# A change to a kernel

A Trainium2 kernel in raw Bass. Each change is traced through the code before it is run; then its result is given, and at the end why.

## The inputs

From the reference program:

~~~python
D_MODEL = 1024
BATCH = 1
SEQ = 256
DEPTH = 2
N_META = 16
GRID_W = 64
BLOCK = 128
FRONT_PAD = BLOCK - N_META
EPS = 1e-6
D_FF = 4 * D_MODEL
A_HEADS = 4
A_DK = 128
A_DV = 128
A_CHUNK = 64
A_CONV = 5
A_QKW = A_HEADS * A_DK
A_VW = A_HEADS * A_DV
B_HEADS = 8
B_KV = 2
B_HD = 64
B_WIN = 128
B_QW = B_HEADS * B_HD
B_KVW = B_KV * B_HD
C_HEADS = 8
C_KV = 2
C_HD = 128
C_QW = C_HEADS * C_HD
C_KVW = C_KV * C_HD
ROPE_THETA = 10000.0
MIX_AB = A_VW + B_QW
AB_SIZES = (A_QKW, A_QKW, A_VW, A_VW, 2 * A_HEADS, 2 * A_HEADS, B_QW, B_KVW, B_KVW)
IN_AB = sum(AB_SIZES)
IN_C = C_QW + 2 * C_KVW
N_MEM = 256
NEG_INF = -1e30
HEAD_DIM = 64
ROPE_DIM = HEAD_DIM // 4
ROPE_THETA_2 = 500000.0
A_HEADS_2 = 8
A_WIDTH = A_HEADS_2 * HEAD_DIM
MOBA_BLOCK = 256
MOBA_TOPK = 3
MOBA_QCHUNK = 32
B_GROUPS = 8
B_WIDTH = B_GROUPS * HEAD_DIM
GMLP_CHUNK = 128
GLA_HEADS = 4
GLA_DK = (D_MODEL // 2) // GLA_HEADS
GLA_DV = D_MODEL // GLA_HEADS
GLA_LOWRANK = 16
GLA_TAU = 16.0
GLA_CHUNK = 64
def setup_inputs(seed=0):
    out = dict(first_inputs(seed))
    for name, value in second_inputs(seed + 1).items():
        if name != "x":
            out[name + "_2"] = value
    return out
def setup_inputs(seed=0):
    import zlib
    import numpy as np
    out = dict(_drawn_inputs(seed))
    spreads = {}
    factors = {'attn_norm_g': 3.498,
     'a_out_norm_g': 5.881,
     'b_q_norm_g': 8.0,
     'b_k_norm_g': 8.0,
     'b_sink': 8.0,
     'c_q_norm_g': 8.0,
     'c_k_norm_g': 8.0,
     'norm_mix_2': 3.08,
     'norm_mem_q_2': 8.0,
     'norm_mem_kv_2': 8.0,
     'norm_ffn_2': 3.991,
     'ev_q_gain_2': 8.0,
     'ev_k_gain_2': 8.0,
     'ev_b_s_2': 8.0,
     'ev_ln_g_2': 8.0,
     'ev_ln_b_2': 8.0,
     'od_b_g_2': 8.0,
     'od_o_gain_2': 7.978,
     'xa_q_gain_2': 8.0,
     'xa_k_gain_2': 8.0}
    for name, (base, spread) in spreads.items():
        noise = np.random.default_rng([zlib.crc32(name.encode()), seed]).standard_normal(out[name].shape)
        drawn = base * np.exp(spread * noise) if base else spread * noise
        out[name] = jnp.asarray(drawn.astype(out[name].dtype))
    for name, factor in factors.items():
        out[name] = (out[name] * factor).astype(out[name].dtype)
    return out
~~~

## The kernel

This version passes the check below. Parts that the changes do not touch are left out, as marked.

~~~python
from contextlib import ExitStack
import numpy as np
import concourse.bass as bass
from concourse import mybir
F32, F32R, I32 = mybir.dt.float32, mybir.dt.float32r, mybir.dt.int32
ALU, ACT, AX = mybir.AluOpType, mybir.ActivationFunctionType, mybir.AxisListType
P = 128
D = 1024
KD = D // P
NMETA, SEQ, GRID_W = 16, 256, 64
T = NMETA + SEQ
REAL = slice(NMETA, T)
# ... lines 13 to 151 left out
def program(nc, w, out):
# ... lines 153 to 155 left out
    with ExitStack() as ctx:
# ... lines 157 to 178 left out
        mx = sb("mx", [P, 14304])
# ... lines 180 to 302 left out
        dve_step, act_step, pool_step, out_sent = sem("dve_step"), sem("act_step"), sem("pool_step"), sem("out_sent")
        M = {n: sem(n) for n in (
            "ab_turned ab_turn_read conv_given conv_done delta_tanh d_blocks d_copied d_cum d_cum_read d_diff d_dm d_egr d_first d_gate_exp d_gates d_gk d_kdec "
            "d_kn d_kq d_ln d_n d_nn d_o1 d_o d_o_read d_qe d_rows d_s d_s_kept d_s_read d_tiles d_turned d_v d_vnew d_w d_w_copied d_wk "
# ... lines 307 to 346 left out
        WINDOW_PAIRS, GATE_TILE = 8, 12
        WINDOW_UNITS = WINDOW_PAIRS + 1
# ... lines 349 to 367 left out
            return conv_four[:, slot, j - 1] if given_taps(c) == 5 else conv_pair[:, slot]
        KEYS, QUERIES, VALUE_HEADS = 0, 1, 2
        delta_sq = {KEYS: area(work, 0, 4, T), QUERIES: area(mx, 9952 + 12 * T, 4, T)}
        delta_r = {KEYS: area(work, 4 * T, 4, T), QUERIES: area(mx, 9952 + 4 * T, 4, T)}
        delta_heads = {KEYS: qkv[:, 4:8], QUERIES: qkv[:, 0:4], VALUE_HEADS: qkv[:, 8:12]}
        delta_tanh = {KEYS: area(work, 4 * T, 4, T), QUERIES: area(work, 4 * T, 4, T), VALUE_HEADS: area(mx, 9952, 4, T)}
        SILU_TURN = {QUERIES: 1, KEYS: 2, VALUE_HEADS: 3}
        PREPARED = CHAINS[0:2] + FIRST + CHAINS[2:]
        CHAIN_BANKS = dict(zip(CHAINS, ((tile_bank[0], tile_bank[1]), (tile_bank[2], tile_bank[3]), (b4, b6), (b5, b7))))
        KEY_BANKS = {2: tile_bank[1], 1: tile_bank[3]}
        EARLY_PARTS = 4
        def part_bank(t):
            return b6 if t < EARLY_PARTS else tile_bank[t % 4]
        KEY_DECAYS, QUERY_DECAYS = ((0, 0), (2, 1), (1, 0), (1, 1)), ((0, 1), (1, 0), (1, 1), (2, 0))
        KEY_NORMS = ((1, 0), (1, 1), (2, 0), (0, 1))
        VALUES = ((0, 0), (2, 1), (1, 0), (1, 1), (2, 0), (0, 1))
        TOP = 6
        def prepared(chain):
            return PREPARED.index(chain) + 1
        def made(chain):
            return CHAINS.index(chain) + 1
        def products_order(chain):
            return FIRST.index(chain) + 1 if chain in FIRST else CHAINS.index(chain) + 3
        def chain_at(level, chain):
            return 4 * (level - 1) + CHAINS.index(chain) + 1
        def tokens_of(chain):
            s, e = TILES[chain[0]]
            return s, e, e - s
        def heads_of(n):
            return [slice(h * n, (h + 1) * n) for h in range(A_HEADS)]
        def first_bank(d, what):
            at_ = 64 * (3 * d + what % 3)
            return b7[:, at_:at_ + 64]
        def row_bank(chain):
            return first_bank(chain[1], 0) if chain[0] == 0 else CHAIN_BANKS[chain][0][:]
        def key_bank(chain):
            return first_bank(chain[1], 1) if chain[0] == 0 else KEY_BANKS[chain[0]][:]
        def query_bank(chain):
            return first_bank(chain[1], 2) if chain[0] == 0 else CHAIN_BANKS[chain][0][:]
        def chain_place(chain):
            at_ = 0
            for c, (s, e) in enumerate(TILES):
                for d in range(2):
                    if (c, d) == chain:
                        return at_, 4 * (e - s)
                    at_ += 4 * (e - s)
        def inverse(chain):
            at_, n = chain_place(chain)
            return inner[:, 2176 + at_:2176 + at_ + n]
        def inner_product(chain):
            at_, n = chain_place(chain)
            return inner[:, at_:at_ + n]
        def decayed_queries(c, d):
            s, e = TILES[c]
            return (qe_f, qe_b)[d][:, 4 * s:4 * e]
        def last_token(chain):
            return (tokens_of(chain)[2] - 1) * (1 - chain[1])
        def off_blocks(d, b):
            low, high = slice(0, b), slice(b, 2 * b)
            for at_ in range(0, P, 2 * b):
                rows, cols = (low, high) if d == 0 else (high, low)
                yield slice(at_ + rows.start, at_ + rows.stop), slice(at_ + cols.start, at_ + cols.stop)
        def tiles():
            return [slice(s, s + TILE) for s in range(0, P, TILE)]
        def columns(h, cols):
            return slice(h * P + cols.start, h * P + cols.stop)
        def half_of(chain):
            return slice(64 * chain[1], 64 * chain[1] + 64)
        V_BANKS = {(0, 0): tile_bank[1], (2, 1): tile_bank[0], (1, 0): tile_bank[3], (1, 1): b5, (2, 0): tile_bank[0], (0, 1): b4}
        WK_BANKS = {(1, 0): tile_bank[2], (1, 1): b4, (2, 0): b6, (0, 1): b7}
# ... lines 438 to 444 stand in the diff
            return ws_rows[:, g // 4, g % 4 * P:(g % 4 + 1) * P]
        def first_of(name):
            return phases[name].first
        block = ctx.enter_context(nc.Block())
        @block.sync
        def _(sp):
            sp.dma_start(ident, w["shape_tables"][:, 0:P]).then_inc(ident_in, 16)
            sp.dma_start(meta_rows[0:NMETA], w["meta_tokens"]).then_inc(x_in, 16)
            sp.dma_start(x_rows, w["x"][0].rearrange("(m p) d -> p m d", p=P)).then_inc(x_in, 16)
            def rows(target, at, n, source):
                sp.dma_start(target[at:at + n], source).then_inc(rows_in, 16)
            def late_parameters():
                R = LATE_ROWS
                rows(late_rows, R["conv"], 60, w["conv_w_a"].rearrange("o j (t p) -> (o j t) p", p=P))
                for name, key in (("a_out", "a_out_norm_g"), ("c_q", "c_q_norm_g"), ("c_k", "c_k_norm_g")):
                    rows(late_rows, R[name], 1, w[key])
                for name, key in (("b_q", "b_q_norm_g"), ("b_k", "b_k_norm_g"), ("ev_q", "ev_q_gain_2"), ("ev_k", "ev_k_gain_2")):
                    for half in range(2):
                        rows(late_rows[:, 64 * half:64 * half + 64], R[name], 1, w[key])
                for name, key in (("xa_q", "xa_q_gain_2"), ("xa_k", "xa_k_gain_2")):
                    rows(late_rows, R[name], 4, w[key].rearrange("l (r p) -> (l r) p", p=P))
                rows(late_rows, R["od_o"], 8, w["od_o_gain_2"].rearrange("o h (r p) -> (o h r) p", p=P))
                rows(late_rows, R["od_b"], 4, w["od_b_g_2"].rearrange("o (r p) -> (o r) p", p=P))
            def load(b, loads, g=None):
                if b == phases["ab_qkvz"].first:
                    for half, (into, width, source) in enumerate(loads):
                        sp.wait_ge(low_split, 4 * (b - 2) + 2 * half + 2)
                        sp.dma_start(raw[:, b % 2, :, into:into + width], source)\
                            .then_inc(raw_in[b % 2] if half else first_half_in, 16)
                    return
                if b >= 2:
                    sp.wait_ge(low_split, looped(4 * (b - 1), 4 * LOOP_BLOCKS, g))
                for into, width, source in loads:
                    chunks = source.shape[1]
                    slot = raw[:, b % 2]
                    if wide[b]:
                        target = slot.rearrange("p (k two) n -> p k (two n)", two=2)[:, 0:chunks]
                    else:
                        target = slot[:, 0:chunks, into:into + width]
                    sp.dma_start(target, source).then_inc(raw_in[b % 2], 16)
            for name, ph in phases.items():
                if ph.up is not None:
                    load(ph.first, ph.blocks[0])
                    with sp.Fori(0, (N_UNITS - 2) // LOOP_UNITS) as g:
                        load(ph.first + 1, [(0, BLOCK, ph.up[2 * g + 1])], g)
                        load(ph.first + 2, [(None, 0, ph.down[2 * g])], g)
                        load(ph.first + 3, [(0, BLOCK, ph.up[2 * g + 2])], g)
                        load(ph.first + 4, [(None, 0, ph.down[2 * g + 1])], g)
                    for i in range(ph.n - 3, ph.n):
                        load(ph.first + i, ph.blocks[i])
                else:
                    for i, loads in enumerate(ph.blocks):
                        load(ph.first + i, loads)
                        if ph.first + i == 0:
                            sp.dma_start(cst[:, P:cw], w["shape_tables"][:, P:cw]).then_inc(cst_in, 16)
                            late_parameters()
        @block.tensor
        def _(pe):
            op = [0]
            def split_ready(b, q, g=None):
                pe.wait_ge(low_split, looped(4 * b + q + 1, 4 * LOOP_BLOCKS, g))
            def transposed_tile(q, x, ts, bank, ready=None):
                n = ts.stop - ts.start
                for k in range(KD):
                    if ready is not None:
                        pe.wait_ge(operand_split, ready[k])
                    for i, (wx, ux) in enumerate(((w_hi, 0), (w_hi, 1), (w_lo, 0))):
                        mm = pe.matmul(bank[:, 0:n], wx[:, q, k * P:(k + 1) * P], x[ux][:, k, ts],
                                       start=k == 0 and i == 0, stop=k == KD - 1 and i == 2)
                return mm
# ... lines 515 to 606 left out
            at = [WINDOW_UNITS]
# ... lines 608 to 1092 left out
            head_norms([(1, T, blk64)] * 5, between=lambda i: kvb_tile(i) if i < 3 else qkvz_tile(i - 3))
            pe.wait_ge(tile_read, tile_at[b + 1])
            for m, (s, e) in enumerate(TILES):
                if m == 0:
                    pe.transpose(b6[0:2 * NMETA, 0:P], v_meta, ident)
                else:
                    pe.transpose(b6[0:e - s, m * P:(m + 1) * P], hn_t[:, 0, s:e], ident)
                mm = pe.transpose(b7[0:e - s, m * 16:(m + 1) * 16], hn_t[0:16, 1, s:e], ident[0:16, 0:16])
            mm.then_inc(M["ab_turned"], 1)
            pe.wait_ge(hn_scaled, hn[0])
            pe.wait_ge(M["kv_dup"], 1)
            window_split = op[0]
            def window_scores(k):
                if k >= 1:
                    pe.wait_ge(at_biased, k)
                if k < WINDOW_PAIRS:
                    m, j = pair_of(k)
                    for i in range(2):
                        mm = pe.matmul((b4, b5)[i][:, 0:T], qb[pair_heads(i), j, slice(*TILES[m])], kdup[pair_heads(i), j // 2],
                                       start=True, stop=True)
                else:
                    pe.wait_ge(M["q_meta"], 1)
                    for g in range(2):
                        mm = pe.matmul(b4[pair_heads(g), 0:T], q_meta[64:128, 4 * g:4 * g + 4], kdup[64:128, g],
                                       start=True, stop=True)
                mm.then_inc(at_scored, 1)
            def window_turn(k):
                pe.wait_ge(at_prob, k + 1)
                if k >= 1:
                    pe.wait_ge(at_copied, k)
                probs = win_s[:, k % 2]
                if k < WINDOW_PAIRS:
                    for i in range(2):
                        for c, keys in enumerate(head_blocks(i)):
                            pe.transpose(b6[:, (2 * i + c) * P:(2 * i + c + 1) * P], probs[:, keys], ident)
                    mm = pe.transpose(tile_bank[3][0:2 * NMETA, 0:P], probs[:, META_BLOCK], ident)
                else:
                    for c, (s, e) in enumerate(TILES):
                        mm = pe.transpose(b6[0:e - s, c * P:(c + 1) * P], probs[:, 1 + s:1 + e], ident)
                mm.then_inc(at_turned, 1)
            def window_values(k):
                pe.wait_ge(at_copied, k + 1)
                pe.wait_ge(operand_split, window_split + k)
                if k < WINDOW_PAIRS:
                    g = pair_of(k)[1] // 2
                    pe.matmul(b7[:, 0:P], win_vm[0:2 * NMETA, g], win_pt[0:2 * NMETA, 4], start=True, stop=False)
                    for c in range(2):
                        for i in range(2):
                            mm = pe.matmul(b7[pair_heads(i), 0:P], vb[:, 1 + c, pair_heads(g)], win_pt[:, 2 * i + c],
                                           start=False, stop=c == 1)
                else:
                    for g, odd in ((0, 0), (0, 1), (1, 0), (1, 1)):
                        for c, (s, e) in enumerate(TILES):
                            by_head = win_pt[0:e - s, c].rearrange("p (h q) -> p h q", q=NMETA)
                            mm = pe.matmul(b7[pair_heads(odd), 32 * g:32 * g + 32].rearrange("p (h q) -> p h q", q=NMETA),
                                           vb[0:e - s, c, pair_heads(g)], by_head[:, 4 * g + odd:4 * g + 4:2], start=c == 0,
                                           stop=c == 2)
                mm.then_inc(at_summed, 1)
            def delta_sum(which):
                if which == KEYS:
                    pe.wait_ge(tile_read, tile_at[first_of("ab_out")])
                    pe.wait_ge(at_biased, WINDOW_PAIRS)
                else:
                    pe.wait_ge(M["d_ln"], 1)
                pe.wait_ge(M["d_sq"], 2)
                for h in range(A_HEADS):
                    mm = pe.matmul(delta_sums(h), ones, delta_sq[which][:, h], start=True, stop=True)
                mm.then_inc(M["d_qsum"], 1)
            turn_list = list(delta_turns())
            def delta_turn(i, m, source):
# ... lines 1163 to 1170 stand in the diff
                for h in range(A_HEADS):
                    mm = pe.transpose(tile_bank[i % 4][0:e - s, h * P:(h + 1) * P], qkv[:, source + h, s:e], ident)
                mm.then_inc(M["d_turned"], 1)
            def delta_decays():
                pe.wait_ge(M["d_gates"], 1)
                for c, (s, e) in enumerate(TILES):
                    n = e - s
                    for d in range(2):
                        mm = pe.matmul(tile_bank[3][0:n, 8 * c + 4 * d:8 * c + 4 * d + 4], table(("tri_f", "tri_b")[d])[0:n, 0:n],
                                       decay[0:n, c, 4 * d:4 * d + 4], start=True, stop=True)
                mm.then_inc(M["d_cum"], 1)
            for k in range(WINDOW_UNITS + 1):
                if k < 7:
                    window_scores(k)
                    qkvz_tile(2 * k + 2)
                if k == 6:
                    window_scores(7)
                if k == 0:
                    pe.wait_ge(M["ab_turn_read"], 1)
                if k == 1:
                    pe.wait_ge(at_copied, 1)
                    delta_decays()
                if k >= 1:
                    window_values(k - 1)
                if k < 6:
                    qkvz_tile(2 * k + 3)
                if k == 1:
                    pe.wait_ge(M["d_cum_read"], 1)
                if k < WINDOW_UNITS:
                    window_turn(k)
                if k == 6:
                    window_scores(8)
                    qkvz_tile(15)
                if k == 7:
                    delta_sum(KEYS)
                if k == 8:
                    delta_sum(QUERIES)
            for i, (m, source) in enumerate(turn_list):
                delta_turn(i, m, source)
            op[0] += WINDOW_UNITS
            window_ready = op[0]
            gated_delta()
            head_norms([(1, T, ones)] * 4, between=lambda i: window_part(EARLY_PARTS + i))
            op[0] += 4
            block_wide(first_of("ab_out") + 1, 0, 4, full, op[0] - 4)
            mlp_relu("mlp0", full)
            ready = chunks_ready()
            def memory_turns(lo, hi):
                for k in range(lo, hi):
                    turn_rows((b4, b5), [(m * P, P, mem_rows[:, m, k * P:k * P + P]) for m in range(2)])
            def query_swap(n):
                pe.wait_ge(tile_read, tile_at[first_of("c_q")] + n + 1)
                if n >= 2:
                    pe.wait_ge(query_turned, n - 1)
                pe.matmul((b6, b7)[n % 2][:, 0:SEQ], turn_gain, qc[:, n], start=True, stop=True).then_inc(query_swapped, 1)
            def head_sum(n):
                query_sum((b5, tile_bank[0])[n // 4], [(2 * (n % 4) + m, [head_sq[:, n % 2, m * P:m * P + P]]) for m in range(2)])
            def key_swap(i):
                pe.wait_ge(hn_scaled, key_norms + i + 1)
                if i:
                    pe.wait_ge(hn_roped, ropes[0] + i)
                pe.matmul(b4[:, 0:T], table("swap_pairs"), hn_n[:, i, 0:T], start=True, stop=True).then_inc(hn_swapped, 1)
            def query_step(n):
                if n == 1:
                    pe.wait_ge(turn_read, n_turn[0])
                if n in (1, 2):
                    hn_sum(key_norms + n - 1, 1, T, ones)
                if n == 3:
                    pe.wait_ge(hn_ln, key_norms + 2)
                if n in (3, 5):
# ... lines 1241 to 1441 left out
        def _(act):
# ... lines 1443 to 1521 left out
            at = [WINDOW_UNITS]
# ... lines 1523 to 1654 left out
            def log_and_exp():
                nc.scalar.preload_act_table_set("natural_log_exp_and_others")
# ... lines 1657 to 1715 left out
                if k >= 1:
                    act.wait_ge(at_summed, k)
                if k < WINDOW_PAIRS:
                    act.activation(win_pt[:, 0:4], b6[:].rearrange("p (c q) -> p c q", q=P), ACT.Copy)
                    ins = act.activation(win_pt[0:2 * NMETA, 4], tile_bank[3][0:2 * NMETA, 0:P], ACT.Copy)
                else:
                    act.activation(win_pt[0:NMETA, 0], b6[0:NMETA, 0:P], ACT.Copy)
                    ins = act.activation(win_pt[:, 1:3], b6[:, P:3 * P].rearrange("p (c q) -> p c q", q=P), ACT.Copy)
                ins.then_inc(at_copied, 1)
            def window_result(k):
                act.wait_ge(at_summed, k + 1)
                if k < WINDOW_PAIRS:
                    m, j = pair_of(k)
                    ins = act.activation(product[0][:, 4 + j, slice(*TILES[m])], b7[:, 0:P], ACT.Copy)
                else:
                    ins = act.activation(product[0][:, 4:8, 0:NMETA], b7[:, 0:4 * NMETA].rearrange("p (c q) -> p c q", q=NMETA),
                                         ACT.Copy)
                ins.then_inc(operand_high, 1)
                op[0] += 1
            def delta_logs(which):
                act.wait_ge(M["d_qsum"], which + 1)
                for h in range(A_HEADS):
                    ins = act.activation(delta_r[which][:, h], delta_sums(h), ACT.Ln, bias=eps)
                ins.then_inc(M["d_ln"], 1)
                act.wait_ge(M["d_ln"], which + 1)
                act.activation(delta_r[which], delta_r[which], ACT.Exp, scale=-0.5).then_inc(M["d_rs"], 1)
            def next_split(c):
                split_high(ab + 1 + c // 4, c % 4)
            def conv_products(c):
                act.wait_ge(tile_read, tile_at[ab] + c + 1)
                if c >= 4:
                    act.wait_ge(M["conv_done"], {10: 8, 11: 10}.get(c, c - 3))
                for j in range(given_taps(c)):
                    ins = act.activation(given_part(c, j) if j else qkv[:, c], xa[:, c, j:j + T], ACT.Copy,
                                         scale=col("conv", 12 * j + c))
                ins.then_inc(M["conv_given"], 1)
            def half_tanh(which):
                act.wait_ge(M["conv_done"], 4 * SILU_TURN[which])
                act.activation(delta_tanh[which], delta_heads[which], ACT.Tanh, scale=0.5).then_inc(M["delta_tanh"], 1)
            def head_squares(which):
                act.wait_ge(M["silu_done"], SILU_TURN[which])
                act.activation(delta_sq[which], delta_heads[which], ACT.Square, scale=0.5).then_inc(M["d_sq"], 1)
            for k in range(WINDOW_UNITS + 1):
                if k == 0:
                    next_split(1)
                if k < 5:
                    conv_products(2 * k)
                if k < 7:
                    window_exponents(k)
                if k == 5:
                    conv_products(10)
                if k == 2:
                    nc.scalar.preload_act_table_set("exp_and_others")
                if k == 3:
                    half_tanh(QUERIES)
                if k == 4:
                    head_squares(QUERIES)
                if k < 6:
                    next_split(2 * k + 2)
                if k == 2:
                    act.wait_ge(M["d_cum_read"], 1)
                    act.activation(necc[0:NMETA, 0], gcc[0:NMETA, 0], ACT.Exp)
                    act.activation(necc[:, 1:3], gcc[:, 1:3], ACT.Exp).then_inc(M["d_gate_exp"], 1)
                if k == 8:
                    delta_logs(KEYS)
                if k >= 1:
                    window_result(k - 1)
                if k < 6:
                    next_split(2 * k + 3)
                if k < 5:
# ... lines 1786 to 1803 stand in the diff
                act.activation((v_tok if source == 8 else k_tok)[0:n, m], tile_bank[i % 4][0:n, 0:4 * P].rearrange(
                    "p (h d) -> p h d", h=4), ACT.Copy, scale=0.5 if source == 8 else 1.0).then_inc(M["d_copied"], 1)
            def decays(chain):
                (c, d), n = chain, tokens_of(chain)[2]
                dh = slice(4 * d, 4 * d + 4)
                act.wait_ge(M["d_diff"], prepared(chain))
                act.activation(dm[chain][0:n, 0:4 * n], dm[chain][0:n, 0:4 * n], ACT.Exp).then_inc(M["d_dm"], 1)
                if chain in KEY_DECAYS:
                    ins = act.activation(kdf[0:n, c, dh], d_tmp[0:n, c, dh], ACT.Exp)
                if chain in KEY_DECAYS and chain in QUERY_DECAYS:
                    rows = row_bank(chain)[:, 0:4 * n].rearrange("p (h i) -> p h i", h=4)
                    act.activation(egl[:, c, dh], rows[:, :, last_token(chain)], ACT.Exp)
                if chain in QUERY_DECAYS:
                    ins = act.activation(decayed_queries(c, d), row_bank(chain)[:, 0:4 * n], ACT.Exp)
                ins.then_inc(M["d_egr"], 1)
            def first_copy(level):
                for d in range(2):
                    act.wait_ge(M["f_w"], 2 * level)
                    act.activation(wt[0, d][0:NMETA], first_bank(d, 3)[0:NMETA], ACT.Copy, scale=-1.0).then_inc(M["f_w_copied"], 1)
            def gather_blocks(chain):
                act.wait_ge(M["d_nn"], prepared(chain))
                for block in tiles():
                    ins = act.activation(xt_tiles[chain][block], nn[chain][block].rearrange("p (h i) -> p h i", h=4)[:, :, block],
                                         ACT.Copy, scale=-1.0)
                ins.then_inc(M["d_blocks"], 1)
            r0, r1, r2, r3 = CHAINS
            decays(r0)
            decays(r1)
            gather_blocks(r0)
            gather_blocks(r1)
            for chain in FIRST:
                decays(chain)
            decays(r2)
            decays(r3)
            first_copy(1)
            gather_blocks(r2)
            first_copy(2)
            gather_blocks(r3)
            first_copy(3)
            for level in range(1, TOP + 1):
                for chain in CHAINS:
                    bank = CHAIN_BANKS[chain][0]
                    act.wait_ge(M["d_w"], chain_at(level, chain))
                    rows = slice(0, P) if level < TOP else half_of((chain[0], 1 - chain[1]))
                    ins = act.activation(wt[chain][rows, 0:HALF], bank[rows, 0:HALF], ACT.Copy, scale=-1.0)
                    ins.then_inc(M["d_w_copied"], 1)
                if level == TOP - 1:
                    for r, chain in enumerate(CHAINS):
                        act.wait_ge(M["d_y"], r + 1)
                        for rows, cols in off_blocks(chain[1], 32):
                            at_ = cols.start % TILE
                            ins = act.activation(inverse(chain)[rows].rearrange("p (h i) -> p h i", h=4)[:, :, cols],
                                                 CHAIN_BANKS[chain][0][rows, 0:HALF].rearrange("p (h i) -> p h i", h=4)
                                                 [:, :, at_:at_ + 32], ACT.Copy)
                        ins.then_inc(M["d_x5"], 1)
            out_block = phases["ab_out"].first
            split_high(out_block, 2)
            split_high(out_block, 3)
            split_high(out_block + 1, 0)
            for i, chain in enumerate(KEY_NORMS):
                if i == 2:
                    split_high(out_block + 1, 1)
                n = 4 * tokens_of(chain)[2]
                act.wait_ge(M["d_wk"], i + 1)
                act.activation(wk[chain][:, 0:n], WK_BANKS[chain][:, 0:n], ACT.Copy, scale=-1.0).then_inc(M["d_wk_copied"], 1)
            act.wait_ge(M["d_o1"], 1)
            act.activation(o_delta[:, :, TILES[1][0]:TILES[1][1]], O_BANKS[1][:].rearrange("p (h i) -> p h i", h=4), ACT.Copy)\
                .then_inc(M["d_o_read"], 1)
            act.wait_ge(tile_read, tile_at[phases["ab_qkvz"].first] + 16)
            act.activation(za, za, ACT.Silu).then_inc(M["silu_r"], 1)
# ... lines 1874 to 2093 left out
        def _(dve):
# ... lines 2095 to 2217 left out
            at = [WINDOW_UNITS]
# ... lines 2219 to 2419 left out
            dve.tensor_copy(hab[0:NMETA, 0], b7[0:NMETA, 0:16])
            dve.tensor_copy(hab[:, 1:3], b7[:, 16:48].rearrange("p (m d) -> p m d", m=2)).then_inc(M["ab_turn_read"], 1)
            dve.wait_ge(misc_in, 16 * N_MISC_LOADS)
            link(dve.tensor_tensor(sink_of, table("meta_head"), sink, ALU.mult))
            dve.tensor_reduce(sink_meta, sink_of, AX.X, ALU.add).then_inc(M["sink_meta"], 1)
            dve.tensor_tensor(d_tmp, hab[:, :, 8:16], dt_bias.unsqueeze(1).to_broadcast([P, 3, 8]), ALU.add)\
                .then_inc(M["d_first"], 1)
            def window_logits(k):
                s = k % 2
                if k >= 2:
                    dve.wait_ge(at_turned, k - 1)
                if k < WINDOW_PAIRS:
                    m, j = pair_of(k)
                    dve.tensor_copy(win_s[:, s, 0:2 * SINK_KEYS:2 * SINK_KEYS - 1], sink[:, 2 * j:2 * j + 2])
                    dve.wait_ge(at_scored, k + 1)
                    for i in range(2):
                        distance = early_table(f"ndist{m}")[:, NMETA * (1 - i):NMETA * (1 - i) + T]
                        ins = dve.scalar_tensor_tensor(win_s[:, s, head_keys(i)], distance, 2.0 ** (-(2 * j + i + 1)),
                                                       (b4, b5)[i][:, 0:T], ALU.mult, ALU.add)
                    heads = 2
                else:
                    dve.tensor_copy(win_s[:, s, 0:1], sink_meta)
                    dve.wait_ge(at_scored, k + 1)
                    ins = dve.scalar_tensor_tensor(win_s[:, s, head_keys(0)], early_table("ndist0"), table("meta_slope"), b4[:, 0:T],
                                                   ALU.mult, ALU.add)
                    heads = 1
                ins.then_inc(at_biased, 1)
                dve.wait_ge(at_biased, k + 1)
                dve.tensor_reduce(win_nm[:, s, 0:heads], win_s[:, s, 0:heads * SINK_KEYS].rearrange("p (i c) -> p i c", i=heads),
                                  AX.X, ALU.max, negate=True).then_inc(at_max, 1)
            def window_normalise(k):
                s, heads = k % 2, 2 if k < WINDOW_PAIRS else 1
                dve.wait_ge(at_exp, k + 1)
                link(dve.reciprocal(win_inv[:, s, 0:heads], win_den[:, s, 0:heads]))
                for i in range(heads):
                    probs = win_s[:, s, head_keys(i)]
                    ins = dve.tensor_scalar(probs, probs, win_inv[:, s, i:i + 1], None, ALU.mult)
                ins.then_inc(at_prob, 1)
            def window_low(k):
                if k < WINDOW_PAIRS:
                    m, j = pair_of(k)
                    ts = slice(*TILES[m])
                    low_part(product[1][:, 4 + j, ts], b7[:, 0:P], product[0][:, 4 + j, ts])
                else:
                    low_part(product[1][:, 4:8, 0:NMETA], b7[:, 0:4 * NMETA].rearrange("p (c q) -> p c q", q=NMETA),
                             product[0][:, 4:8, 0:NMETA])
            def delta_gates():
                dve.wait_ge(M["d_gate_exp"], 1)
                link(dve.tensor_scalar(beta, beta, 1.0, None, ALU.add))
                dve.reciprocal(beta, beta)
                dve.wait_ge(M["d_first"], 1)
                link(dve.scalar_tensor_tensor(d_tmp2, d_tmp, 0.0, d_tmp2, ALU.max, ALU.add))
                link(dve.tensor_scalar(d_tmp2, d_tmp2, -1.0, None, ALU.mult))
                dve.tensor_tensor(decay, d_tmp2, neg_a.unsqueeze(1).to_broadcast([P, 3, 8]), ALU.mult)\
                    .then_inc(M["d_gates"], 1)
            def delta_norm(which):
                heads = delta_heads[which].rearrange("p h t -> p (h t)")
                dve.wait_ge(M["d_rs"], which + 1)
                dve.scalar_tensor_tensor(heads, heads, 0.5 * P ** -0.5 if which == QUERIES else 0.5,
                                         delta_r[which].rearrange("p h t -> p (h t)"), ALU.mult, ALU.mult)\
                    .then_inc(M["d_normed"], 1)
            def double_silu(which):
                dve.wait_ge(M["delta_tanh"], SILU_TURN[which])
                dve.scalar_tensor_tensor(delta_heads[which], delta_tanh[which], 1.0, delta_heads[which], ALU.add, ALU.mult)\
                    .then_inc(M["silu_done"], 1)
            dve.wait_ge(M["sink_meta"], 1)
            for k in range(WINDOW_UNITS + 1):
                if k < 7:
                    window_logits(k)
                if k < 6:
# ... lines 2490 to 2513 stand in the diff
                if k == 3:
                    double_silu(QUERIES)
# ... lines 2516 to 2521 stand in the diff
            def key_columns(chain):
                c, d = chain
                return tokens_of(chain)[2], c, slice(4 * d, 4 * d + 4)
            def differences(chain):
                n, c, dh = key_columns(chain)
                d = chain[1]
                if c:
                    dve.wait_ge(M["d_rows"], made(chain))
                else:
                    dve.wait_ge(M["f_ready"], 2)
                rows = row_bank(chain)[0:n, 0:4 * n]
                if chain in KEY_DECAYS:
                    dve.tensor_tensor(d_tmp[0:n, c, dh], by_head(rows)[:, :, last_token(chain)], gcc[0:n, c, dh], ALU.subtract)
                for h, hs in enumerate(heads_of(n)):
                    ins = dve.scalar_tensor_tensor(dm[chain][0:n, hs], rows[:, hs], gcc[0:n, c, 4 * d + h:4 * d + h + 1],
                                                   table(("neg_f", "neg_b")[d])[0:n, 0:n], ALU.subtract, ALU.add)
                ins.then_inc(M["d_diff"], 1)
            def key_products(chain):
                n, c, dh = key_columns(chain)
                d = chain[1]
                dve.wait_ge(M["d_dm"], prepared(chain))
                if c:
                    dve.wait_ge(M["d_gk"], 1 if chain[0] == 2 else 2)
                else:
                    dve.wait_ge(M["d_egr"], prepared(FIRST[1]))
                for h, hs in enumerate(heads_of(n)):
                    ins = dve.scalar_tensor_tensor(nn[chain][0:n, hs], key_bank(chain)[0:n, hs],
                                                   beta[0:n, c, 4 * d + h:4 * d + h + 1], dm[chain][0:n, hs], ALU.mult, ALU.mult)
                ins.then_inc(M["d_nn"], 1)
            def query_products(chain):
                n = tokens_of(chain)[2]
                if chain[0]:
                    dve.wait_ge(M["d_kq"], made(chain))
                dve.tensor_tensor(inner_product(chain)[0:n], query_bank(chain)[0:n, 0:4 * n], dm[chain][0:n, 0:4 * n], ALU.mult)\
                    .then_inc(M["d_n"], 1)
            def level_mask(level, n):
                cols = min(n, TILE)
                return early_table(f"level{level}")[0:n, 0:cols].unsqueeze(1).to_broadcast([n, 4, cols])
            def first_identity(d):
                x, n = inverse((0, d))[0:NMETA], NMETA
                dve.wait_ge(M["d_nn"], prepared((0, d)))
                link(dve.tensor_tensor(by_head(x), by_head(nn[0, d][0:n]), level_mask(0, n), ALU.mult))
                dve.tensor_tensor(by_head(x), ident[0:n, 0:n].unsqueeze(1).to_broadcast([n, 4, n]), by_head(x), ALU.subtract)\
                    .then_inc(M["f_x"], 1)
            def first_turned():
                for d in range(2):
                    dve.wait_ge(M["f_t"], 2)
                    dve.tensor_copy(xt[0, d][0:NMETA], first_bank(d, 3)[0:NMETA]).then_inc(M["f_xt"], 1)
            def first_level(level):
                mask = level_mask(level, NMETA).bitcast(I32)
                for d in range(2):
                    dve.wait_ge(M["f_y"], 2 * level)
                    if level < 3:
                        dve.wait_ge(M["f_xt"], 2 * (level - 1) + d + 1)
                        dve.copy_predicated(by_head(xt[0, d][0:NMETA]), mask, by_head(first_bank(d, 4)[0:NMETA]))\
                            .then_inc(M["f_xt"], 1)
                    dve.wait_ge(M["f_x"], 2 * (level - 1) + d + 1)
                    dve.copy_predicated(by_head(inverse((0, d))[0:NMETA]), mask, by_head(first_bank(d, 5)[0:NMETA]))\
                        .then_inc(M["f_x"], 1)
            def turn_identity(chain):
                r = CHAINS.index(chain)
                dve.wait_ge(M["d_tiles"], r + 1)
                dve.wait_ge(M["d_blocks"], r + 1)
                dve.copy_predicated(x_tiles[chain], level_mask(0, P).bitcast(I32), xt_tiles[chain]).then_inc(M["d_x"], 1)
                dve.wait_ge(M["d_x"], r + 1)
                dve.transpose(xt[chain][:, HALF:BLOCK], xt[chain][:, 0:HALF]).then_inc(M["d_xt"], 1)
            out_block = phases["ab_out"].first
            def add_part(k):
                gt = tile_at[out_block] + k
                dve.wait_ge(tile_summed, gt + 1)
# ... lines 2592 to 3016 left out
        def _(pool):
# ... lines 3018 to 3045 left out
            for c in range(12):
# ... lines 3047 to 3055 left out
                ins.then_inc(M["conv_done"], 1)
# ... lines 3057 to 3072 left out
            pool.wait_ge(M["conv_done"], 12)
# ... lines 3074 to 3131 left out
~~~

## The check

Each version is built for the chip and then run in the instruction-level simulator with its race detector on. The run must end, and the outputs must be finite and agree with the reference within bounds. A version can fail by a data race, a semaphore race, a deadlock, NaN or inf, wrong values, a read of memory that it has not written, or a refusal by the build. The simulator fills memory that was never written with NaN and refuses most reads of bytes that still belong to an earlier tile.

## Change 1, to the kernel above

~~~diff
--- before.py
+++ after.py
@@ -438,7 +438,7 @@
         S_BANKS = (tile_bank[1], tile_bank[2])
         O_BANKS = (tile_bank[3], b6, b7)
         def delta_turns():
-            for source in (8, 4):
+            for source in (4, 8):
                 for m in range(3):
                     yield m, source
         def ws_rows_at(g):
@@ -1163,8 +1163,8 @@
                 s, e = TILES[m]
                 if source == 4:
                     pe.wait_ge(M["d_normed"], 1)
+                    pe.wait_ge(M["d_ln"], 2)
                 else:
-                    pe.wait_ge(M["d_ln"], 2)
                     pe.wait_ge(M["silu_done"], SILU_TURN[VALUE_HEADS])
                 if i >= 4:
                     pe.wait_ge(M["d_copied"], i - 3)
@@ -1786,18 +1786,19 @@
                     conv_products(2 * k + 1)
                 if k == 5:
                     half_tanh(KEYS)
-                if k == 6:
-                    conv_products(11)
                 if k < WINDOW_UNITS:
                     window_copies(k)
                 if k == 6:
                     window_exponents(7)
+                    conv_products(11)
                     head_squares(KEYS)
                     window_exponents(8)
-                    half_tanh(VALUE_HEADS)
                     log_and_exp()
                 if k == 8:
+                    act.wait_ge(M["conv_done"], 12)
                     delta_logs(QUERIES)
+            nc.scalar.preload_act_table_set("exp_and_others")
+            half_tanh(VALUE_HEADS)
             for i, (m, source) in enumerate(delta_turns()):
                 n = TILES[m][1] - TILES[m][0]
                 act.wait_ge(M["d_turned"], i + 1)
@@ -2490,24 +2491,23 @@
                     qkvz_step(2 * k + 1)
                 if k == 6:
                     double_silu(KEYS)
-                if k == 7:
-                    window_logits(8)
-                if k < WINDOW_UNITS:
+                if k < WINDOW_UNITS and k != 7:
                     window_normalise(k)
                 if k == 6:
                     window_logits(7)
+                    window_low(5)
                     qkvz_step(13)
+                    window_normalise(7)
                 if k == 7:
+                    window_logits(8)
                     qkvz_step(15)
-                if k == 8:
-                    double_silu(VALUE_HEADS)
                 if k == 1:
                     dve.wait_ge(M["d_cum"], 1)
                     dve.tensor_copy(gcc[0:NMETA, 0], tile_bank[3][0:NMETA, 0:8])
                     dve.tensor_copy(gcc[:, 1:3], tile_bank[3][:, 8:24].rearrange("p (c h) -> p c h", c=2)).then_inc(M["d_cum_read"], 1)
                 if k < 7:
                     qkvz_step(2 * k + 2)
-                if k >= 1:
+                if k >= 1 and k != 6:
                     window_low(k - 1)
                 if k == 0:
                     delta_gates()
@@ -2516,6 +2516,8 @@
                 if k == 8:
                     delta_norm(KEYS)
                     delta_norm(QUERIES)
+                if k == 9:
+                    double_silu(VALUE_HEADS)
             dve.wait_ge(M["d_cum_read"], 1)
             def by_head(ap):
                 return ap.rearrange("p (h i) -> p h i", h=4)
~~~

### Trace

1. The hunks in order.
 - `delta_turns()`: sources become (4, 8), so the key tiles are i = 0..2 and the value tiles i = 3..5.
 - PE `delta_turn`: the wait `d_ln` 2 moves from the source 8 branch to the source 4 branch.
 - ACT loop: `conv_products(11)` goes after `window_exponents(7)`. `half_tanh(VALUE_HEADS)` goes after the loop behind a table preload. A wait `conv_done` 12 stands before `delta_logs(QUERIES)`.
 - DVE loop: `window_low(5)` and `window_normalise(7)` move into k = 6, and `window_logits(8)` to k = 7 after them. `double_silu(VALUE_HEADS)` leaves k = 8.
 - DVE: `double_silu(VALUE_HEADS)` appears at k = 9.

2. Coverage of the DVE calls. Normalise: k = 0..6 and 8 by the guard, 7 inside k = 6, giving 0..8 in order. Low: `k >= 1 and k != 6` gives 0..4 at k = 1..5, then 5 early in k = 6, then 6, 7, 8 at k = 7, 8, 9. Logits: 0..6, then 7 at k = 6 and 8 at k = 7. Each runs once and in order, so `at_prob`, `at_biased` and the operand counts keep their meaning.

3. Does `window_low(5)` wait for something behind it? It needs `window_result(5)` on ACT, which waits `at_summed` 6. PE gives that in `window_values(5)` at k = 6, behind `window_scores(6)`, tile 14 and `window_scores(7)`. Scores(7) needs `at_biased` 7, given by logits(6) earlier in DVE's k = 6. Values(5) needs `at_copied` 6 and `window_split + 5`, meaning copies(5) on ACT and low(0..4) on DVE, all from k = 5 or before. Step 13 and normalise(7) are not in this path. It closes provided that tile 14 needs no later DVE step; its wait lines are left out. With weight chunks one block ahead (`ab + 1 + c // 4`), tile 14 uses split 10, and steps 10 to 12 have been issued by the end of k = 5.

4. Does `window_normalise(7)` in k = 6 close a cycle? It waits `at_exp` 8. ACT reaches exponents(7) after result(5) and copies(6). The opening lines of copies are left out; their data come from turn(6), which waits `at_prob` 7 from normalise(6), issued before logits(7). Exponents(7) needs the maximum that logits(7) publishes. Logits(7) waits `at_turned` 6 and `at_scored` 8, both available. In the new ACT order conv_products(11) stands behind exponents(7), so its wait `conv_done` 10 is not on this path. Acyclic.

5. The last windows. Scores(8) waits `at_biased` 8, given in k = 6. Logits(8) at DVE k = 7 waits `at_turned` 7 and `at_scored` 9. Exponents(8) follows conv_products(11) and `head_squares(KEYS)`, which wait `conv_done` 10 and `silu_done` 2; `double_silu(KEYS)` came at the top of DVE k = 6. Values(6) waits `window_split + 6`, which low(5) supplies. At k = 8, normalise(8) gives `at_prob` 9, turn(8) follows, then copies(8). Low(7) needs result(7), which ACT issues before copies(8). No loop.

6. Buffer reuse. b7: values(6) overwrites only after operand 6, so low(5) has read it. `win_s` slot 1: logits(7) fills it, exponents(7) and normalise(7) work in place under `at_exp` 8. Slot 0: normalise(6), turn(6), then logits(8) under `at_turned` 7. `win_inv` slot 1 is read through `link`, a wait on the reciprocal; the Trainium skill's VectorE page says a scalar operand read straight behind its writer is stale without such a wait. Is `tile_bank[3]` safe when turn(7) can run earlier relative to step 15? In both orders normalise(7) precedes `qkvz_step(15)`, so the freedom is not new. `qkvz_tile`'s bank choice is left out and cannot be settled here.

7. Convolution storage. `delta_r[QUERIES]` is mx columns 11040 to 12127 (9952 + 4*272). The old `half_tanh(VALUE_HEADS)` waited `conv_done` 12 (4 * 3) before the query logs. The move would drop that wait, but the new `act.wait_ge(M["conv_done"], 12)` stands directly before the query logs. Pool produces conv 11 from conv_products(11) at k = 6, so the wait is met. `delta_logs(KEYS)` comes earlier, but writes work 1088 to 2175, the key tanh area, whose reader `double_silu(KEYS)` is covered by `silu_done` 2 in head_squares(KEYS).

8. Value tanh and silu. After ACT's k = 9, `half_tanh` writes mx 9952 to 11039, next to `delta_r[QUERIES]` (from 11040) and clear of it. It gives `delta_tanh` 3. ACT gets there after result(8), which needs values(8) and so low(7), both independent of the value silu. DVE at k = 9 does low(8), then waits `delta_tanh` 3 and gives `silu_done` 3. Increment order queries, keys, values still matches `SILU_TURN` 1, 2, 3.

9. Tables. Tanh stands in `exp_and_others`, per the Trainium skill's ScalarE page, and so does Exp, which `decays` uses next. The logs run before the new preload, under `log_and_exp`. The function set is right at each printed use.

10. Key and value turns. i = 0 waits `d_normed` 1 and `d_ln` 2: keys are normalised by DVE at k = 8, and ACT has read both sets of sums before any tile bank is rewritten. `d_normed` 1 can only be the key increment, since DVE runs `delta_norm(KEYS)` first. i = 3 waits `silu_done` 3 before it transposes qkv rows 8..11. i = 4 and 5 wait `d_copied` 1 and 2, freeing banks 0 and 1. ACT walks the same generator, so `source == 8` selects `v_tok` and scale 0.5 for i = 3..5. PE and ACT agree.

11. Could ACT's early `k_tok` write hit something the old order protected? `k_tok` is now written possibly before `silu_done` 3. Its address is left out; sharing mx 9952 to 11039 with the value tanh would be a race, and no printed line places it there. Likewise, a hidden wait such as `d_copied` 3 for the value tiles alone would now name the key tiles. Those consumers, in `gated_delta` and after Pool's `conv_done` 12, are left out. A wait for all 6 would be indifferent.

12. Delayed conv_products(11): it waits `tile_read` for tile 11 (step 11, DVE k = 5) and `conv_done` 10, as before. Pool gets conv 11 later, and only `half_tanh(VALUE_HEADS)`, the new ACT wait and Pool's own wait 12 ask for it. None of these precedes its supply on ACT.

13. Weighing. Window calls are complete, no wait cycle appears, and the two protections that moved (`conv_done` 12, `d_ln` 2) were put back ahead of their users. The riskiest new access is the earlier key transposition into the tile banks and its copy into `k_tok`, closed for the banks by `pe.wait_ge(M["d_ln"], 2)` in the source 4 branch. What remains is an unseen consumer that counts `d_copied` by source, or a storage overlap of `k_tok`; these would show as a race. The forecast is a pass.

Verdict before the run: it passes the check (chance of passing: 75 in 100).

### Result

The version passed the check.

## Why change 1 passed

A near version failed with a data race:

~~~text
RaceCondition: Single-core race (core 0)
WRITE(mx) without proper synchronization with prior op READ(mx) which is Pool instruction #78, but this WRITE is only synchronized with Pool instructions through #73.
Prior Instruction I-19524 :  PL TensorTensor wait:S[conv_given]>=12 out=[dt.float32@mx_set+9680:[[14304, 128], [1, 272]]] in=[dt.float32@mx_set+9680:[[14304, 128], [1, 272]], dt.float32@mx_set+11040:[[14304, 128], [1, 272]]] op=AluOpType.add  update:S[pool_step]++1
[cut]
~~~

From that version to this one:

~~~diff
--- before.py
+++ after.py
@@ -1796,4 +1796,5 @@
                     log_and_exp()
                 if k == 8:
+                    act.wait_ge(M["conv_done"], 12)
                     delta_logs(QUERIES)
             nc.scalar.preload_act_table_set("exp_and_others")
~~~

`delta_logs(QUERIES)` writes `delta_r[QUERIES]`, mx columns 9952 + 4 * 272 = 11040 to 12127. Pool's convolution uses scratch there: the message shows a `TensorTensor` that waited `conv_given` 12 and reads 272 columns at mx 11040. In the kernel before the change, `half_tanh(VALUE_HEADS)` at k = 6 waited `conv_done` 4 * 3 = 12 on ACT, so the query logs at k = 8 came after all Pool reads. The change moves that call behind the loop. Among the printed ACT waits, the strongest on `conv_done` before the logs would then be 10, from `conv_products(11)`.

The near version has exactly this gap. The detector found a write to mx ordered only through Pool instruction #73, with the read at #78. The message as cut does not name the writer; it is likely the first `Ln` of `delta_logs(QUERIES)`. The one added line, `act.wait_ge(M["conv_done"], 12)`, stands directly before that call and orders it. Pool can meet the wait, since ACT gives the twelfth `conv_given` at k = 6.

The deciding rule, from the message and the code, is that a write over another engine's scratch must wait for that engine's last read. The simulator pass and the race report are both simulator runs; the chip was not run.

The trace in hindsight. The forecast was right. Step 7 decided it: it placed `delta_r[QUERIES]` at 11040, saw that the moved `half_tanh(VALUE_HEADS)` had carried the `conv_done` 12 wait, and named the line that restores it. Step 1 misstates one detail of the diff: `window_low(5)` does not move into k = 6, since the old loop already called it there as `window_low(k - 1)`, and it only moves earlier within k = 6. Nothing later in the trace rests on this. Step 3's "tile 14 uses split 10" rests on left-out lines, as do the opening of `window_copies` in step 4, the bank choice in step 6 and the `k_tok` address and `d_copied` consumers in step 11. The pass settles the doubts of steps 6 and 11 for the simulator, which reported no race, and shows no deadlock behind step 3's proviso. It says nothing about the chip. Step 13 ranked the bank reuse as riskiest, while the near version broke at the place step 7 treats.

To carry over. When a call that waits on another engine's progress is moved later, check each write left in front of it that reuses that engine's scratch, and find the wait that now covers the last read.
